# A change to a kernel

A Trainium2 kernel in raw Bass. Each change is traced through the code before it is run; then its result is given, and at the end why.

## The inputs

From the reference program:

~~~python
D_MODEL = 1024
BATCH = 1
SEQ = 256
DEPTH = 4
CHUNK = 64
QBLOCK = 128
ROPE_THETA = 10000.0
EPS = 1e-6
N_MIXERS = 3
N_A = (DEPTH + 2) // 3
N_B = (DEPTH + 1) // 3
N_C = DEPTH // 3
A_WIDTH = D_MODEL
CONV_WIDTH = 3
B_HEADS = 16
B_HEAD_DIM = 64
B_WIDTH = B_HEADS * B_HEAD_DIM
IDX_HEADS = 8
IDX_DIM = 64
IDX_ROPE_DIM = 32
TOPK_MAX = 256
B_IN_COLS = 4 * B_WIDTH + IDX_HEADS * IDX_DIM + IDX_DIM + IDX_HEADS
C_HEADS = 16
C_Q_LORA = 384
C_KV_LORA = 256
C_NOPE = 64
C_ROPE = 32
C_V = 64
C_QK = C_NOPE + C_ROPE
C_WIDTH = C_HEADS * C_V
C_IN_COLS = C_Q_LORA + C_KV_LORA + C_ROPE + C_WIDTH
DEPTH_2 = 2
N_MIXERS_2 = 2
EXPAND = 2
D_INNER = EXPAND * D_MODEL
POOL_WINDOWS = (2, 4, 8, 16)
N_POOL_GROUPS = len(POOL_WINDOWS)
POOL_GROUP_DIM = D_INNER // N_POOL_GROUPS
SB_HEADS = 16
SB_QK_DIM = 64
SB_V_DIM = D_INNER // SB_HEADS
SB_QK_WIDTH = SB_HEADS * SB_QK_DIM
Q_BLOCK = 128
RMS_EPS = 1e-6
N_POOL_LAYERS = (DEPTH_2 + 1) // 2
N_SB_LAYERS = DEPTH_2 // 2
def setup_inputs(seed=0):
    out = dict(first_inputs(seed))
    for name, value in second_inputs(seed + 1).items():
        if name != "x":
            out[name + "_2"] = value
    return out
def setup_inputs(seed=0):
    import zlib
    import numpy as np
    out = dict(_drawn_inputs(seed))
    spreads = {}
    factors = {'b_norm': 2.781,
     'b_q_norm': 8.0,
     'b_k_norm': 8.0,
     'c_norm': 8.0,
     'c_q_lat_norm': 8.0,
     'c_kv_lat_norm': 8.0,
     'c_q_norm': 8.0,
     'c_k_norm': 8.0,
     'norm_g_2': 4.042,
     'pool_scale_2': 7.192,
     'norm_f_2': 2.712}
    for name, (base, spread) in spreads.items():
        noise = np.random.default_rng([zlib.crc32(name.encode()), seed]).standard_normal(out[name].shape)
        drawn = base * np.exp(spread * noise) if base else spread * noise
        out[name] = __import__('jax').numpy.asarray(drawn.astype(out[name].dtype))
    for name, factor in factors.items():
        out[name] = (out[name] * factor).astype(out[name].dtype)
    return out
~~~

## The kernel

This version passes the check below. Parts that the changes do not touch are left out, as marked.

~~~python
from contextlib import ExitStack
import numpy as np
import concourse.bass as bass
from concourse import mybir
F32 = mybir.dt.float32
F32R = mybir.dt.float32r
I32 = mybir.dt.int32
ACT = mybir.ActivationFunctionType
ALU = mybir.AluOpType
ds = bass.ds
P = 128
D = 1024
T = 256
NK = D // P
NT = T // P
# ... lines 16 to 21 left out
HEADS = 16
W384 = 384
# ... lines 24 to 26 left out
A0, B0, C0, A1, P0, S0, END = 0, 10, 22, 36, 46, 62, 78
# ... lines 28 to 30 left out
C_ID, C_ONE, C_TRI, C_RB, C_RI, C_SEL1, C_SEL2, C_INV = 0, 128, 256, 384, 512, 640, 671, 701
C_IROW, C_COLS = 703, 751
# ... lines 33 to 60 left out
        self.eng, self.sem, self.n, self.reg, self.per = eng, sem, 0, None, 0
    def value(self):
        return self.n if self.reg is None else self.reg * self.per + self.n
    def link(self, ins):
        self.n += 1
        ins.then_inc(self.sem, 1)
        self.eng.wait_ge(self.sem, self.value())
# ... lines 68 to 71 left out
def build(nc, a, out):
    ctx = ExitStack()
    with ctx:
# ... lines 75 to 77 left out
        def put(name, shape, dt=F32):
            n = int(np.prod(shape[1:])) * 4
            offset = base[0]
            base[0] = (offset + n + 31) // 32 * 32
            return at(name, shape, dt, offset)
# ... lines 83 to 87 left out
        xh, xl = put("xh", [P, NK, T], F32R), put("xl", [P, NK, T], F32R)
# ... lines 89 to 93 left out
        arena = put("arena", [P, 48, T])
# ... lines 95 to 106 left out
        vB = at("vB", [P, NT, 1024], F32, arena_at + 16 * tile_bytes)
# ... lines 108 to 123 left out
        cst = put("cst", [P, C_COLS])
# ... lines 125 to 127 left out
        table = put("table", [P, 2, T])
        hf = put("hf", [P, 3, 2, NT * HEADS])
        nf = put("nf", [P, NT * HEADS])
        mask = put("mask", [P, W384])
        pick = put("pick", [P, W384])
        r = put("r", [P, T])
        r2 = put("r2", [P, T])
# ... lines 135 to 141 stand in the diff
        fh = at("fh", [HEADS, T], F32R, work_at + 16 * W384)
        fl = at("fl", [HEADS, T], F32R, work_at + 20 * W384)
        fac = put("fac", [P, 6, NT * HEADS])
        fq, nfq, fk, mean, scrap, cf = (fac[:, i, :] for i in range(6))
        RR, LMEAN, LFAC, LSCR, A96, B96, KR96 = 0, 6, 10, 14, 18, 20, 22
        ident16 = put("ident16", [HEADS, HEADS], F32R)
        ytmp = put("ytmp", [P, T])
        assert base[0] <= 229344, base[0]
        acc = ctx.enter_context(nc.psum_tensor("acc", [P, 4, 512], F32))
        aux = ctx.enter_context(nc.psum_tensor("aux", [P, 4, 512], F32))
        sems = {}
        def sem(name):
            if name not in sems:
                sems[name] = ctx.enter_context(nc.semaphore(name))
            return sems[name]
# ... lines 157 to 178 left out
        TOKEN_UNITS = (B0, B0 + 2, B0 + 3, B0 + 4, B0 + 5)
        TOKEN_TILES = (32, 0, 8, 4, 12)
# ... lines 181 to 187 stand in the diff
        for u in range(C0 + 4, C0 + 8):
            shapes[u] = (2, 512)
# ... lines 190 to 197 left out
        for first in (A0 + 8, B0 + 10, C0 + 12, A1 + 8):
            shapes[first] = shapes[first + 1] = (4, 1024)
        for first in (P0 + 12, S0 + 12):
            for u in range(first, first + 4):
                shapes[u] = (4, 1024)
        def unit_shape(u):
            return shapes.get(u, (8, 512))
# ... lines 205 to 210 stand in the diff
        def free_slot(eng, u):
            eng.wait_ge(lo_ready, 2 * u - 2)
        @block.sync
        def _(sp):
            def load(u, pieces):
                if u >= 2:
                    free_slot(sp, u)
                for dst, src in pieces:
                    sp.dma_start(dst, src).then_inc(landed[u % 2], 16)
            def slot(u, k, c):
                return raw[u % 2][:, 0:k * c].rearrange("p (k c) -> p k c", k=k)
            def rows(w, k0, k, c0, c):
# ... lines 223 to 231 left out
            def conv_layer(u0, j):
# ... lines 233 to 237 left out
                def whole(dst, f, signal):
                    to = dst[:, :].rearrange("p (k c) -> p k c", k=8)
                    for s in range(4):
                        sp.dma_start(to[:, :, s * P:s * P + P], src[s][:, :, f * P:f * P + P]).then_inc(signal, 16)
                def step(b, f, guard):
                    dst = slot(b, 8, 512)
                    if guard is not None:
                        sp.wait_ge(lo_ready, guard)
                    for s in range(4):
                        sp.dma_start(dst[:, :, s * P:s * P + P], src[s][:, :, ds(f * P, P)])\
                            .then_inc(landed[b], 16)
# ... lines 249 to 255 stand in the diff
                    step(1, 3, 4)
# ... lines 257 to 259 left out
                with sp.Fori(2 if u0 == 0 else 1, 4) as i:
                    for b in range(2):
                        step(b, i * 2 + b, i * 4 + 2 * (u0 + b) - 2)
# ... lines 263 to 268 stand in the diff
                    sp.dma_start(xrow[:, t, c], a["x"][0, t * P:(t + 1) * P, c]).then_inc(sem(f"x_in{half}"), 16)
            conv_layer(A0, 0)
            w = a["b_w_in"][0]
            for n, c in enumerate((4096, 4608, 0, 1024, 512, 1536, 2048, 3072, 2560, 3584)):
# ... lines 273 to 298 left out
            for t in range(NT):
                sp.wait_ge(sem("row_ready"), t + 1)
                sp.wait_ge(sem("row_ready_v"), t + 1)
                sp.dma_start(out[0, t * P:(t + 1) * P, :], yrow[:, t, :]).then_inc(sem("stored"), 16)
            sp.wait_ge(sem("stored"), 16 * NT)
        @block.scalar
        def _(act):
            me = Chain(act, sem("act_chain"))
            A = nc.scalar.activation
            def small_inputs(first):
                rows = ((G_A, "a_norm", 16), (G_CW, "a_conv_w", 48), (G_CB, "a_conv_b", 16), (G_B, "b_norm", 8),
                        (G_C, "c_norm", 8), (G_N2, "norm_g_2", 16), (G_NF, "norm_f_2", 8),
                        (G_QL, "c_q_lat_norm", 3), (G_KVL, "c_kv_lat_norm", 2))
                for col, name, c in rows[:1] if first else rows[1:]:
                    act.dma_start(grow[col:col + c, 0, :], a[name].rearrange("(n c) -> n c", c=P))\
                        .then_inc(sem("a_norm_in" if first else "grow_in"), 16)
# ... lines 315 to 330 left out
            def split_quarter(u, q):
                if q == 0:
                    act.wait_ge(landed[u % 2], 64 * (u // 2))
                    act.wait_ge(unit_done, u - 1)
                c = half_cut(u)[1] // 4
                ins = A(whi[u % 2][:, c * q:c * q + c], raw[u % 2][:, c * q:c * q + c], ACT.Copy)
                if q % 2:
                    ins.then_inc(hi_ready, 1)
            def split(u, part=(0, 1)):
                cut, end = half_cut(u)
                if 0 in part:
                    act.wait_ge(landed[u % 2], 64 * (u // 2))
                    if u >= 2:
                        act.wait_ge(unit_done, u - 1)
                    split_half(u % 2, 0, cut)
                if 1 in part:
                    split_half(u % 2, cut, end)
# ... lines 348 to 359 left out
            def root(m):
                act.wait_ge(sem("ms_ready"), m + 1)
                A(rT[:, 2:4], rT[:, 0:2], ACT.Sqrt).then_inc(sem("sd_ready"), 1)
            def y_high(count, dst, src):
                act.wait_ge(sem("y_ready"), count)
                A(dst, src, ACT.Copy).then_inc(sem("yh_ready"), 1)
            y_count = [0]
            def conv_layer(u0, m):
                cgS, zr, sz, yA = (arena[:, n, :] for n in (10, 12, 14, 17))
                def step(b, i, j, u):
                    act.wait_ge(unit_done, u + 1)
                    A(cgS, acc_tile(b, 1), ACT.Copy).then_inc(sem("cg_ready"), 1)
                    act.wait_ge(landed[b], i * 64 + 64 * (u0 // 2 + 1))
                    third = isinstance(u, int) and u == A0
                    split_half(b, 0, SLOT // 2, third)
                    act.wait_ge(sem("zr_ready"), ky + j + 1)
                    A(sz, zr, ACT.Silu).then_inc(sem("sz_ready"), 1)
                    split_half(b, SLOT // 2, SLOT, third)
                    act.wait_ge(sem("y_ready"), y0 + j + 1)
                    A(yh[:, ds(j, 1), :], yA, ACT.Copy).then_inc(sem("yh_ready"), 1)
                y0 = y_count[0]
                ky = 0 if m == 0 else 8
                for b in range(2):
                    step(b, 0, b, u0 + b)
                with act.Fori(1, 4) as i:
                    for b in range(2):
                        step(b, i, i * 2 + b, i * 2 + (u0 + b))
                y_count[0] += 8
                split(u0 + 10)
# ... lines 389 to 403 stand in the diff
            nc.scalar.preload_act_table_set("natural_log_exp_and_others")
            def take_heads(u, rows, squares, t, gain):
                act.wait_ge(unit_done, u + 1)
                src = acc[rows, 2 * (u % 2):2 * (u % 2) + 2, :].rearrange("p b (n t) -> p (b n) t", n=2)
                A(squares, src, ACT.Square)
                A(arena[rows, t:t + 4, :], src, ACT.Copy, scale=G[rows, gain:gain + 1]).then_inc(sem("qk_raw"), 1)
# ... lines 410 to 416 left out
            def token_raw(e):
                act.wait_ge(unit_done, TOKEN_UNITS[e] + 1)
                for j in (2 * e, 2 * e + 1):
                    if j >= 4:
                        act.wait_ge(sem("turned"), j - 3)
                    A(raw_slot(j), acc[:, 2 * (TOKEN_UNITS[e] % 2) + j % 2, :], ACT.Copy, scale=rT[:, 4 + j % 2:5 + j % 2])\
                        .then_inc(sem("tok_raw"), 1)
            def token_squares(e):
                for j in (2 * e, 2 * e + 1):
                    act.wait_ge(sem("tok_raw"), j + 1)
# ... lines 427 to 429 left out
            def token_out(e):
                for j in (2 * e, 2 * e + 1):
                    act.wait_ge(sem("turned"), j + 1)
                    t0, t = TOKEN_TILES[e], j % 2
                    A(arena[:, t0:t0 + 4, t * P:t * P + P], turned_bank(j).rearrange("p (n t) -> p n t", n=4), ACT.Copy)\
                        .then_inc(sem("tok_out"), 1)
# ... lines 436 to 444 left out
            A(kif[:, :], acc[0:72, 2, 0:T], ACT.Copy).then_inc(sem("ki_flat"), 1)
# ... lines 446 to 460 left out
            for h in range(8):
# ... lines 462 to 464 left out
                A(relu[h % 2][:, :], aux[:, h % 2, 0:W384], ACT.Relu).then_inc(sem("idx_relu"), 1)
# ... lines 466 to 481 left out
            token_out(2)
# ... lines 483 to 488 stand in the diff
                    A(v[:, t, 512 * n:512 * n + 512], acc[:, 2 * s + t, :], ACT.Copy,
                      scale=rT[:, 4 + t:5 + t]).then_inc(sem("v_ready"), 1)
            values(vB, B0 + 6, 0, 0)
# ... lines 492 to 507 stand in the diff
                        A(L[:, 0:P], L[:, 0:P], ACT.Exp, bias=st[:, 0:1], scale=neg[:, i:i + 1], accum_out=st[:, 2:3])\
                            .then_inc(sem("exp_ready"), 1)
                        A(L[:, P:W384], L[:, P:W384], ACT.Exp, bias=st[:, 1:2], scale=neg[:, HEADS + i:HEADS + i + 1],
                          accum_out=st[:, 3:4]).then_inc(sem("exp_ready"), 1)
                    if 2 <= i <= HEADS + 1:
                        h = i - 2
                        act.wait_ge(sem("pt_psum"), h0 + h + 1)
                        if h >= 2:
# ... lines 516 to 525 stand in the diff
            softmax_heads(0, None)
            split(C0)
# ... lines 528 to 551 left out
            for n in range(4):
# ... lines 553 to 558 left out
                ins.then_inc(sem("v_ready"), 1)
# ... lines 560 to 581 left out
            for i, (kind, g) in enumerate(POOL_UNITS):
                if kind == "x":
                    split(P0 + i + 2)
                elif kind == "z":
                    split(P0 + i + 2)
                    act.wait_ge(sem("z_raw"), 4 + g + 1)
# ... lines 588 to 611 left out
            for i in range(HEADS + 1):
# ... lines 613 to 624 left out
                if 1 <= i <= HEADS:
# ... lines 626 to 629 left out
                    A(work[:, 4 + h % 2, :], work[:, h % 2, :], ACT.Exp).then_inc(sem("a_ready"), 1)
# ... lines 631 to 646 left out
        def _(dve):
            me = Chain(dve, sem("dve_chain"))
            V = nc.vector
            TT, TS, STT = V.tensor_tensor, V.tensor_scalar, V.scalar_tensor_tensor
# ... lines 651 to 661 left out
            def split_quarter(u, q):
                if q % 2 == 0:
                    dve.wait_ge(hi_ready, 2 * u + 1 + q // 2)
                c = half_cut(u)[1] // 4
                c = slice(c * q, c * q + c)
                ins = TT(wlo[u % 2][:, c], raw[u % 2][:, c], whi[u % 2][:, c].bitcast(F32), ALU.subtract)
                if q % 2:
                    ins.then_inc(lo_ready, 1)
            def split(u, part=(0, 1)):
                cut, end = half_cut(u)
                if 0 in part:
                    dve.wait_ge(hi_ready, 2 * u + 1)
                    split_half(u % 2, 0, cut)
                if 1 in part:
                    dve.wait_ge(hi_ready, 2 * u + 2)
                    split_half(u % 2, cut, end)
            def renorm(m, gain):
                for c in range(5):
                    if c < 4:
# ... lines 681 to 684 left out
                        elif m:
                            dve.wait_ge(unit_done, (A0, B0, C0, A1, P0, S0, END)[m])
# ... lines 687 to 732 left out
            def take(u, t, name, scale=None, s=None):
                dve.wait_ge(unit_done, u + 1)
                for c in range(2):
                    src, dst = two(acc[:, 2 * (u % 2 if s is None else s) + c, :]), arena[:, t + 2 * c:t + 2 * c + 2, :]
                    if scale is None:
                        ins = TT(dst, src, rb, ALU.mult)
                    else:
                        ins = STT(dst, src, scale, rb, ALU.mult, ALU.mult)
                ins.then_inc(sem(name), 1)
# ... lines 742 to 751 left out
            def conv_layer(u0, j2, k):
# ... lines 753 to 756 left out
                def step(b, j, u):
# ... lines 758 to 772 left out
                    TT(yA, c1, g, ALU.mult).then_inc(sem("y_ready"), 1)
# ... lines 774 to 787 left out
            def rope_sin(rows, sin, n):
# ... lines 789 to 793 left out
                TT(sin_part[rot[0] % 2][rows, 0:n, :], src, by, ALU.mult).then_inc(sem("side_used"), 1)
# ... lines 795 to 829 left out
            def token_turn(e):
                for j in (2 * e, 2 * e + 1):
                    t, n = j % 2, 16 if e == 0 else 32
                    dve.wait_ge(sem("tok_raw"), j + 1)
# ... lines 834 to 846 left out
            def half_mean(g):
                dve.wait_ge(sem("square_used"), 4 * g + 4)
                TS(half_heads(0, g), half_heads(0, g), 1 / 64, EPS, ALU.mult, ALU.add).then_inc(sem("hmB_ready"), 1)
            def half_factor(g):
# ... lines 851 to 855 left out
                TS(nq, q, -1.0, None, ALU.mult).then_inc(sem("hfB_ready"), 1)
# ... lines 857 to 895 left out
            def top64(lo, hi):
# ... lines 897 to 901 left out
                TS(pick[:, lo:hi], s, (HIDDEN + TAKEN) / 2, NEG, ALU.is_gt, ALU.mult).then_inc(sem("picked"), 1)
# ... lines 903 to 908 left out
            top64(P, W384)
            split(B0 + 7, (0,))
            token_turn(4)
            token_sums(4)
# ... lines 913 to 918 stand in the diff
                dve.wait_ge(sem("yl_ready"), gate_n[0])
                TT(ytmp[:, :], o, arena[:, z0 + t, :], ALU.mult).then_inc(sem("y_ready"), 1)
                gate_n[0] += 1
            gate_n = [8]
            def softmax_heads(layer, bias, z0, last_out):
# ... lines 924 to 939 stand in the diff
                        me.link(ins)
                        by = f.rearrange("p (t h) -> p h t", t=NT)[:, i, :]
                        TT(st[:, 0:2], st[:, 0:2], by, ALU.mult).then_inc(sem("logits"), 1)
                    if 1 <= i <= HEADS:
                        h = i - 1
                        dve.wait_ge(sem("exp_ready"), 2 * (h0 + h) + 2)
                        L, st = logit_buf(h)
                        me.link(V.reciprocal(st[:, 2:4], st[:, 2:4]))
# ... lines 948 to 955 stand in the diff
                    if layer == 1 and 5 <= i < 9:
                        split_quarter(last_out, i - 5)
# ... lines 958 to 977 left out
            TS(arena[K4, 39, :], arena[K4, 38, :], G[K4, G_CK:G_CK + 1], None, ALU.mult).then_inc(sem("krg"), 1)
# ... lines 979 to 983 left out
            TS(cf[:, LMEAN:LMEAN + 4], cf[:, LMEAN:LMEAN + 4], EPS, None, ALU.add).then_inc(sem("lms_ready"), 1)
# ... lines 985 to 1041 left out
            def pool_y_low(g):
                dve.wait_ge(sem("yh_ready"), 32 + g + 1)
                rows = slice(4 * (g % 2), 4 * (g % 2) + 4)
# ... lines 1045 to 1047 left out
            for i, (kind, g) in enumerate(POOL_UNITS):
# ... lines 1049 to 1057 left out
                elif kind == "z":
# ... lines 1059 to 1064 left out
                    ins.then_inc(sem("z_raw"), 1)
                else:
# ... lines 1067 to 1071 left out
                    ins.then_inc(sem("y_ready"), 1)
# ... lines 1073 to 1092 left out
            for i in range(HEADS + 3):
                if 1 <= i <= HEADS:
# ... lines 1095 to 1097 left out
                    STT(l, work[:, h % 2, :], 0.0, l, ALU.max, ALU.add).then_inc(sem("sp_ready"), 1)
                if i < HEADS:
# ... lines 1100 to 1102 left out
                    TT(work[:, i % 2, :], aux[:, i % 2, 0:W384], mask[:, :], ALU.add).then_inc(sem("zs_ready"), 1)
# ... lines 1104 to 1114 left out
                if i >= 3:
# ... lines 1116 to 1119 left out
                    TT(ytmp[:, :], acc[:, h % 2, 0:T], arena[:, 32 + h, :], ALU.mult).then_inc(sem("y_ready"), 1)
# ... lines 1121 to 1133 left out
        def _(pool):
            TT, TS = nc.gpsimd.tensor_tensor, nc.gpsimd.tensor_scalar
# ... lines 1136 to 1148 left out
                pool.wait_ge(sem("yh_ready"), yl_n[0])
                TT(dst, src, high.bitcast(F32), ALU.subtract).then_inc(sem("yl_ready"), 1)
            def conv_layer(k):
                cgS, u0t, zr, bgr, sz, c1, g, yA = (arena[:, n, :] for n in (10, 11, 12, 13, 14, 15, 16, 17))
                if k == 1:
                    pool.wait_ge(sem("x_ready"), 13)
                    pool.dma_start(count[:, :], a["counts"].broadcast_to([P, 4 * T])).then_inc(sem("count_in"), 16)
                me.link(nc.gpsimd.memset(upad[:, 0:2], 0.0))
                pool.wait_ge(sem("r2_ready"), k + 1)
                y0 = yl_n[0]
                with pool.Fori(0, 8) as j:
                    pool.wait_ge(sem("u0_ready"), j + (8 * k + 1))
                    TT(upad[:, 2:T + 2], u0t, r2[:, :], ALU.mult).then_inc(sem("u_ready"), 1)
                    pool.wait_ge(sem("acc_free"), j + (8 * k + 1))
                    pool.wait_ge(sem("sz_ready"), j + (8 * k + 1))
                    TT(g, bgr, sz, ALU.mult).then_inc(sem("gate_ready"), 1)
                    pool.wait_ge(sem("yh_ready"), j + (y0 + 1))
                    TT(yl[:, ds(j, 1), :], yA, yh[:, ds(j, 1), :].bitcast(F32), ALU.subtract)\
# ... lines 1167 to 1174 stand in the diff
                    w_ = turned(s)
                    me.link(TS(k_, ang, float(1 / (2 * np.pi)), quarter, ALU.mult, ALU.add))
                    me.link(TS(k_, k_, MAGIC, None, ALU.add))
                    me.link(TS(k_, k_, MAGIC, None, ALU.subtract))
                    src = ang
                    for part in TWO_PI:
                        me.link(TS(part_, k_, -part, None, ALU.mult))
                        me.link(TT(w_, src, part_, ALU.add))
                        src = w_
                    if quarter:
                        me.link(TS(w_, w_, float(np.pi / 2), None, ALU.add))
                    TS(w_, w_, -PI_SAFE, PI_SAFE, ALU.max, ALU.min).then_inc(sem("angle_ready"), 1)
# ... lines 1187 to 1190 left out
                TT(arena[:, 0, :], arena[:, 0, :], arena[:, 1, :], ALU.add).then_inc(sem("sq_sum"), 1)
            for t in range(NT):
# ... lines 1193 to 1200 stand in the diff
            TS(gain_b[:, 2:4, :], gain_b[:, 0:2, :], -1.0, None, ALU.mult).then_inc(sem("gain_neg"), 1)
            pool.wait_ge(sem("gain_neg"), 1)
            pool.wait_ge(sem("trig_ready"), 2)
            cosB, sinB, cosI, sinI = trig[:, 0, :, 0:32], trig[:, 1, :, 0:32], trig[:, 0, :, 32:48], trig[:, 1, :, 32:48]
            for n in range(2):
                for half in range(2):
                    c, other = slice(32 * half, 32 * half + 32), slice(32 - 32 * half, 64 - 32 * half)
# ... lines 1208 to 1210 left out
            for half in range(2):
                c = slice(16 * half, 16 * half + 16)
# ... lines 1213 to 1218 stand in the diff
                e, t = j // 2, j % 2
                pool.wait_ge(sem("tok_turn"), j + 1)
# ... lines 1221 to 1239 left out
            def rope(tiles, cos, rows, use):
# ... lines 1241 to 1245 left out
                TT(tiles, tiles, sin_part[n % 2][rows, 0:tiles.shape[1], :], ALU.add).then_inc(sem("rope_done"), 1)
                rope_n[0] += 1
            ALL, K4, Q4 = slice(0, P), slice(64, 96), slice(0, 96)
            def y_parts(hi, lo):
                pool.wait_ge(sem("y_ready"), yl_n[0] + 1)
                nc.gpsimd.tensor_copy(hi, ytmp[:, :]).then_inc(sem("yh_ready"), 1)
                y_low(lo, ytmp[:, :], hi)
# ... lines 1253 to 1258 stand in the diff
            pool.wait_ge(sem("rope_done"), 1)
            nc.gpsimd.tensor_copy(arena[K4, 16:32, :], arena[K4, 39:40, :].broadcast_to([32, 16, T]))\
                .then_inc(sem("kr_spread"), 1)
            for n in range(8):
                rope(arena[K4, 2 * n:2 * n + 2, :], table[:, 0, :], K4, 1 + n + (4 if n >= 6 else 0))
# ... lines 1264 to 1296 left out
        def _(pe):
            def mm(out_, lhsT, rhs, start, stop=False):
                return nc.tensor.matmul(out_, lhsT, rhs, start=start, stop=stop, skip_group_check=True)
# ... lines 1300 to 1306 left out
            def unit(u, tiles, h, l, before=None, k0=0, first=True, part=None):
                K, C = unit_shape(u)
                wh, wl = w_view(u, K, C)
                ka, kn = part or (0, K)
                for k in range(ka, ka + kn):
                    if u < 2 and k % 4 == 0:
                        pe.wait_ge(sem("first_lo"), 2 * u + k // 4 + 1)
                    if u < 2 and k % 4 == 2:
                        pe.wait_ge(lo_ready, 2 * u + k // 4 + 1)
                    if u >= 2 and k == 0:
                        pe.wait_ge(lo_ready, 2 * u + 1)
                    if u >= 2 and k == (K + 1) // 2:
                        pe.wait_ge(lo_ready, 2 * u + 2)
                    if before:
                        before(k)
                    for n, (o, c, m) in enumerate(tiles):
                        ins = three(o, wh[:, k, c:c + m], wl[:, k, c:c + m], h[:, k0 + k, :], l[:, k0 + k, :],
                                    first and k == 0 and n % 2 == 0)
                if ka + kn == K:
                    ins.then_inc(unit_done, 1)
            def in_tiles(s):
                return [(acc_tile(s, n), P * n, P) for n in range(4)]
            def x_wait(m):
                def before(k):
                    pe.wait_ge(sem("xl_ready"), 8 * m + k + 1)
                    if k == 6 and m == 0:
                        transpose_parameters()
                        pe.wait_ge(sem("cst_in"), 16)
# ... lines 1335 to 1355 left out
            def out_unit(u, k0, h, l, wait, first):
                unit(u, [(aux_tile(n), P * n, P) for n in range(NK)], h, l, wait, k0=k0, first=first)
# ... lines 1358 to 1388 left out
            def conv_layer(u0, m, k, y0):
                unit(u0, in_tiles(0), xh, xl, x_wait(m))
                square_sums(m)
                unit(u0 + 1, in_tiles(1), xh, xl, spread_late(m))
                whv, wlv = zip(*(w_view(b, 8, 512) for b in range(2)))
                with pe.Fori(1, 4) as i:
                    for b in range(2):
                        pe.wait_ge(sem("acc_free"), i * 2 + (8 * k + b - 1))
                        for kt in range(8):
                            if kt in (0, 4):
                                pe.wait_ge(lo_ready, i * 4 + (2 * (u0 + b) + 1 + kt // 4))
                            for n in range(4):
                                ins = three(acc_tile(b, n), whv[b][:, kt, P * n:P * n + P],
                                            wlv[b][:, kt, P * n:P * n + P], xh[:, kt, :], xl[:, kt, :],
                                            kt == 0 and n % 2 == 0)
                        ins.then_inc(unit_done, 1)
                out_pair(u0 + 8, y0)
            conv_layer(A0, 0, 0, 0)
            def token_unit(u, before=None, part=(0, 8)):
                k_, c_ = unit_shape(u)
                wh, wl = w_view(u, k_, c_)
                for k in range(part[0], part[0] + part[1]):
                    if k in (0, 4):
                        pe.wait_ge(lo_ready, 2 * u + 1 + k // 4)
                    if before:
                        before(k)
                    for t in range(NT):
                        tok = slice(t * P, t * P + P)
                        ins = three(acc[:, 2 * (u % 2) + t, 0:c_], xh[:, k, tok], xl[:, k, tok], wh[:, k, :],
                                    wl[:, k, :], k == 0)
                if sum(part) == 8:
                    ins.then_inc(unit_done, 1)
            def turn_tokens(e):
                for j in (2 * e, 2 * e + 1):
# ... lines 1423 to 1425 left out
                        pe.wait_ge(sem("tok_out"), j if j >= 9 else j - 1)
                    for n in range(4):
                        ins = nc.tensor.transpose(o[:, P * n:P * n + P], raw_slot(j)[:, P * n:P * n + P], ident)
                    ins.then_inc(sem("turned"), 1)
# ... lines 1430 to 1434 left out
            token_unit(B0, x_wait(1))
# ... lines 1436 to 1476 left out
            def taken(name, count):
                pe.wait_ge(sem(name), count)
# ... lines 1479 to 1495 left out
            def index_scores(h):
# ... lines 1497 to 1501 left out
                t, rows = 32 + h // 2, slice(64 * (h % 2), 64 * (h % 2) + 64)
                o = aux[:, h % 2, :]
                mm(o[:, 0:P], arena[rows, t, 0:P], arena[rows, 36, 0:P], True)
                mm(o[:, P:W384], arena[rows, t, P:T], arena[rows, 36, :], True).then_inc(sem("idx_s"), 1)
            def turn_at(at):
                def before(k):
                    if k in at:
                        turn_tokens(at[k])
                return before
            taken("tok_raw", 2)
            token_unit(B0 + 2, ki_rows)
            taken("ki_raw", 2)
            token_unit(B0 + 3, ki_turn)
            taken("tok_raw", 4)
            token_unit(B0 + 4, index_scores)
# ... lines 1517 to 1523 stand in the diff
                    if k in (0, 4):
                        pe.wait_ge(lo_ready, 2 * u + 1 + k // 4)
                    for t in range(NT):
                        tok = slice(t * P, t * P + P)
                        ins = three(acc[:, 2 * s + t, :], xh[:, k, tok], xl[:, k, tok], wh[:, k, :],
                                    wl[:, k, :], k == 0)
# ... lines 1530 to 1551 stand in the diff
                    pe.wait_ge(lo_ready, 2 * (B0 + 10) + 1 + k // 2)
                pe.wait_ge(sem("yl_ready"), 8 + k + 1)
                for n in range(4):
                    c = slice(512 * half + P * n, 512 * half + P * n + P)
                    ins = three(sparse_out_tile(4 * half + n), wh[:, k, c], wl[:, k, c], yh[:, k, :], yl[:, k, :],
                                k == 0 and n % 2 == 0)
                if k == 3 and half == 1:
                    ins.then_inc(unit_done, 1)
# ... lines 1560 to 1582 stand in the diff
                                pe.wait_ge(sem("pt_ready"), h - 1)
                            for n in range(3):
                                ins = nc.tensor.transpose(aux[:, 2 + h % 2, n * P:n * P + P],
# ... lines 1586 to 1607 stand in the diff
                u = B0 + 11
                wh, wl = w_view(u, 4, 1024)
# ... lines 1610 to 1618 left out
            def softmax_heads(layer, q, k, v):
                h0 = HEADS * layer
                for i in range(HEADS + 3):
                    if i < HEADS:
                        if i >= 2:
                            pe.wait_ge(sem("logits"), h0 + i - 1)
                        o, qh, kh = aux[:, i % 2, :], q(i), k(i)
                        mm(o[:, 0:P], qh[:, 0:P], kh[:, 0:P], True)
                        mm(o[:, P:W384], qh[:, P:T], kh, True).then_inc(sem("s_psum"), 1)
                    if 2 <= i <= HEADS + 1:
                        h = i - 2
                        pe.wait_ge(sem("p_ready"), h0 + h + 1)
                        if h >= 2:
                            pe.wait_ge(sem("pt_ready"), h0 + h - 1)
# ... lines 1633 to 1635 left out
                        ins.then_inc(sem("pt_psum"), 1)
                    if i >= 3:
                        h = i - 3
                        t, rows = h // 2, slice(64 * (h % 2), 64 * (h % 2) + 64)
                        pe.wait_ge(sem("pt_ready"), h0 + h + 1)
                        if h >= 4 and h % 2 == 0:
                            pe.wait_ge(sem("y_ready"), 8 + 8 * layer + t - 1)
                        o, PT = acc[rows, t % 2, :], work[:, 2 + h % 2, :]
                        mm(o[:, 0:T], v[:, 0, 64 * h:64 * h + 64], PT[:, 0:T], True)
                        mm(o[:, P:T], v[:, 1, 64 * h:64 * h + 64], PT[:, T:W384], False).then_inc(sem("pv_done"), 1)
# ... lines 1646 to 1650 left out
            unit(C0, in_tiles(0), xh, xl, x_wait(2))
# ... lines 1652 to 1751 left out
            unit(S0, in_tiles(0), xh, xl, x_wait(5))
# ... lines 1753 to 1763 left out
            for i in range(HEADS + 2):
                if i < HEADS:
# ... lines 1766 to 1769 left out
                    mm(o[:, T:W384], kh[:, P:T], qh[:, P:T], True).then_inc(sem("z_psum"), 1)
                if 1 <= i <= HEADS:
# ... lines 1772 to 1775 left out
                    o, sp = aux[:, 2 + h % 2, :], work[:, 2 + h % 2, :]
                    mm(o[:, 0:T], tri, sp[:, 0:T], True)
                    mm(o[:, P:T], ones, sp[:, T:W384], False)
                    mm(o[:, T:W384], tri, sp[:, T:W384], False).then_inc(sem("c_psum"), 1)
# ... lines 1780 to 1788 left out
                if i >= 2:
                    h = i - 2
                    pe.wait_ge(sem("a_ready"), h + 1)
                    pe.wait_ge(sem("v_ready"), 8 + 2 * (h // 4 + 1))
                    if h >= 2:
                        pe.wait_ge(sem("y_ready"), 36 + h - 1)
# ... lines 1795 to 1805 left out
            pe.wait_ge(sem("y_ready"), 52)
# ... lines 1807 to 1834 left out
~~~

## The check

Each version is built for the chip and then run in the instruction-level simulator with its race detector on. The run must end, and the outputs must be finite and agree with the reference within bounds. A version can fail by a data race, a semaphore race, a deadlock, NaN or inf, wrong values, a read of memory that it has not written, or a refusal by the build. The simulator fills memory that was never written with NaN and refuses most reads of bytes that still belong to an earlier tile. The race detector takes semaphore waits and drains, with what follows from them, as order. Queue order serves between TensorE's matmuls and transposes, except in the row-tile case below; on another engine it does not order a compute instruction's write after an earlier compute instruction's read, whatever the distance. It also counts as data races, when nothing orders them, two engines on one PSUM bank and 32-partition quadrant, reads included; two matmuls from different row tiles of one tiling mode into one bank and quadrant; and two Pool instructions in which different Q7 cores both read or both write the same 16 partitions, the cores being counted from each operand's start partition. A wait on an engine's compute instruction covers its earlier compute instructions. Most reads of SBUF or PSUM bytes last written under another tensor's name are refused, padding included.

## Change 1, to the kernel above

~~~diff
--- before.py
+++ after.py
@@ -135,7 +135,7 @@
         rT = put("rT", [P, 8])
         wi = put("wi", [P, NT, 8])
         top8 = put("top8", [P, 8])
-        stat = put("stat", [P, 3, 4])
+        stat = put("stat", [P, 4, 4])
         work_at = base[0]
         work = put("work", [P, 6, W384])
         sin_part = [at(f"sin_part{i}", [P, 2, T], F32, work_at + 8 * T * i) for i in range(2)]
@@ -181,7 +181,7 @@
         def turned_bank(j):
             return aux[:, 2 + j % 2, :] if j < 8 else acc[:, 1, :]
         def logit_buf(h):
-            return work[:, (0, 1, 4)[h % 3], :], stat[:, h % 3, :]
+            return work[:, (0, 1, 4, 5)[h % 4], :], stat[:, h % 4, :]
         def aux_tile(n):
             return aux[:, n // 2, (n % 2) * T:(n % 2) * T + T]
         shapes = {B0 + 1: (8, 72), C0 + 2: (8, 160)}
@@ -205,6 +205,7 @@
         def half_cut(u):
             k, c = unit_shape(u)
             return (k + 1) // 2 * c, k * c
+        SPARSE_SPLITS = {first + q: (u, q) for first, u in ((2, B0 + 9), (8, B0 + 10), (12, B0 + 11)) for q in range(4)}
         FILLERS = (("v", 1), ("z", 1), ("z", 2), ("v", 2), ("z", 3), ("v", 3))
         FILL = [(f, 4 * half, 4) for f in range(6) for half in range(2)]
         FILLED = (2, 4, 6, 8, 10, 12)
@@ -249,7 +250,7 @@
                 if u0 == 0:
                     for k in range(8):
                         first_tile(0, k).then_inc(sem(f"first_in{k // 2}"), 16)
-                    sp.dma_start(cst[:, P:C_COLS], a["constants"][:, P:C_COLS]).then_inc(sem("cst_in"), 16)
+                    sp.dma_start(cst[:, P:C_INV], a["constants"][:, P:C_INV]).then_inc(sem("cst_in"), 16)
                     for k in range(8):
                         first_tile(1, k).then_inc(sem(f"second_in{k // 2}"), 16)
                     whole(raw_third, 2, landed[0])
@@ -263,6 +264,7 @@
                 for h in range(2):
                     plain(u0 + 8 + h, a["a_w_out"][j], 4 * h, 0)
             sp.dma_start(ident, a["constants"][:, C_ID:C_ID + P]).then_inc(sem("ident_in"), 16)
+            sp.dma_start(cst[:, C_INV:C_COLS], a["constants"][:, C_INV:C_COLS]).then_inc(sem("inv_in"), 16)
             for half in range(2):
                 c = slice(512 * half, 512 * half + 512)
                 for t in range(NT):
@@ -389,15 +391,15 @@
             renorm(0, G_A)
             for q in range(4):
                 first_quarter(1, q)
-            root(0)
             act.wait_ge(sem("angle_ready"), 2)
             for s in range(2):
                 A(trig[:, s, :, :], work[:, 2 + s, 0:96].rearrange("p (t c) -> p t c", t=NT), ACT.Sin)\
                     .then_inc(sem("trig_ready"), 1)
+            root(0)
+            conv_layer(A0, 0)
             act.wait_ge(sem("angle_ready"), 4)
             for s in range(2):
                 A(table[:, s, :], work[:, s, 0:T], ACT.Sin).then_inc(sem("table_ready"), 1)
-            conv_layer(A0, 0)
             renorm(1, G_B)
             split(B0 + 1)
             root(1)
@@ -483,6 +485,7 @@
             split(B0 + 7, (1,))
             half_root(1)
             token_out(3)
+            split(B0 + 8)
             def values(v, u, n, s):
                 act.wait_ge(unit_done, u + 1)
                 for t in range(NT):
@@ -492,16 +495,17 @@
             def silu(t, n, count):
                 act.wait_ge(sem("z_raw"), count)
                 A(arena[:, t:t + n, :], arena[:, t:t + n, :], ACT.Silu).then_inc(sem("z_ready"), 1)
+            silu(24, 4, 1)
             def softmax_heads(layer, last_out):
                 nc.scalar.preload_act_table_set("natural_log_exp_and_others")
                 h0 = HEADS * layer
                 neg = nf if layer == 0 else nfq
                 y_count[0] += 8
                 for i in range(HEADS + 2):
+                    if layer == 0 and i == 4:
+                        values(vB, B0 + 8, 1, 1)
                     if layer == 0 and i == 2:
                         token_out(4)
-                    if layer == 0 and i == 8:
-                        values(vB, B0 + 8, 1, 1)
                     if i < HEADS:
                         L, st = logit_buf(i)
                         act.wait_ge(sem("logits"), h0 + i + 1)
@@ -516,10 +520,10 @@
                             act.wait_ge(sem("pv_done"), h0 + h - 1)
                         A(work[:, 2 + h % 2, :], aux[:, 2 + h % 2, 0:W384], ACT.Copy)\
                             .then_inc(sem("pt_ready"), 1)
-                    if layer == 0 and i < HEADS:
-                        split_quarter(B0 + 8 + i // 4, i % 4)
-                    if layer == 0 and i in (4, 12):
-                        silu(24 if i == 4 else 28, 4, 1 if i == 4 else 2)
+                    if layer == 0 and i in SPARSE_SPLITS:
+                        split_quarter(*SPARSE_SPLITS[i])
+                    if layer == 0 and i == 11:
+                        silu(28, 4, 2)
                         nc.scalar.preload_act_table_set("natural_log_exp_and_others")
                     if layer == 1 and 3 <= i < 7:
                         split_quarter(last_out, i - 3)
@@ -913,6 +917,8 @@
             half_mean(1)
             split(B0 + 7, (1,))
             half_factor(1)
+            split(B0 + 8)
+            take(B0 + 7, 24, "z_raw")
             def gate(t, z0, o, n, gates):
                 dve.wait_ge(sem("pv_done"), n)
                 dve.wait_ge(sem("z_ready"), gates)
@@ -924,16 +930,16 @@
                 h0 = HEADS * layer
                 f = fqB if layer == 0 else fq
                 for i in range(HEADS + 4):
-                    if layer == 0 and i in (4, 12):
-                        take(B0 + (7 if i == 4 else 9), 24 if i == 4 else 28, "z_raw")
+                    if layer == 0 and i == 10:
+                        take(B0 + 9, 28, "z_raw")
                     if layer == 0 and i >= 5 and i % 2:
                         t = (i - 5) // 2
                         gate(t, z0, acc[:, 0, T * (t % 2):T * (t % 2) + T], h0 + 2 * t + 2, 1 + t // 4)
                     if i < HEADS:
                         (L, st), S = logit_buf(i), aux[:, i % 2, :]
                         dve.wait_ge(sem("s_psum"), h0 + i + 1)
-                        if i >= 3:
-                            dve.wait_ge(sem("pt_psum"), h0 + i - 2)
+                        if i >= 4:
+                            dve.wait_ge(sem("pt_psum"), h0 + i - 3)
                         for n, (lo, hi) in enumerate(((0, P), (P, W384))):
                             ins = V.tensor_tensor_reduce(L[:, lo:hi], S[:, lo:hi], bias[:, lo:hi], -1.0, 3.0e38,
                                                          ALU.add, ALU.min, st[:, n:n + 1])
@@ -948,8 +954,8 @@
                         for n, (lo, hi) in enumerate(((0, P), (P, W384))):
                             ins = TS(L[:, lo:hi], L[:, lo:hi], st[:, 2 + n:3 + n], None, ALU.mult)
                         ins.then_inc(sem("p_ready"), 1)
-                    if layer == 0 and 2 <= i < HEADS + 2:
-                        split_quarter(B0 + 8 + (i - 2) // 4, (i - 2) % 4)
+                    if layer == 0 and i - 2 in SPARSE_SPLITS:
+                        split_quarter(*SPARSE_SPLITS[i - 2])
                     if layer == 1 and i >= 5 and i % 2:
                         t = (i - 5) // 2
                         gate(t, z0, acc[:, t % 2, 0:T], h0 + 2 * t + 2, 4)
@@ -1167,8 +1173,7 @@
                         .then_inc(sem("yl_ready"), 1)
                 yl_n[0] += 8
             pool.wait_ge(sem("pos_in"), 48)
-            pool.wait_ge(sem("cst_in"), 16)
-            me.link(nc.gpsimd.tensor_copy(arena[:, 24, :], table[:, 1, :].bitcast(I32)))
+            pool.wait_ge(sem("inv_in"), 16)
             me.link(nc.gpsimd.tensor_copy(pos_f[:, :], pos_i[:, :]))
             def angles(ang, k_, part_, turned):
                 for s, quarter in ((0, 0.25), (1, 0.0)):
@@ -1193,8 +1198,6 @@
                 me.link(TS(ang[:, 0, t, :], cst[:, C_IROW:C_IROW + 48], pos_f[:, t:t + 1], None, ALU.mult))
             angles(ang[:, 0, :, :], ang[:, 1, :, :], ang[:, 2, :, :],
                    lambda s: work[:, 2 + s, 0:96].rearrange("p (t c) -> p t c", t=NT))
-            me.link(TS(arena[:, 25, :], arena[:, 24, :], cst[:, C_INV + 1:C_INV + 2], None, ALU.mult))
-            angles(arena[:, 25, :], arena[:, 26, :], arena[:, 27, :], lambda s: work[:, s, 0:T])
             def by_token(ap):
                 return ap.rearrange("p (t c) -> p t c", t=1).broadcast_to([P, NT, ap.shape[1]])
             pool.wait_ge(sem("gain_in"), 32)
@@ -1213,6 +1216,9 @@
                 nc.gpsimd.tensor_copy(idx_tab[:, 0, :, c], cosI).then_inc(sem("tab_ready"), 1)
                 TS(idx_tab[:, 1, :, c], sinI, 1.0 if half else -1.0, None, ALU.mult).then_inc(sem("tab_ready"), 1)
             conv_layer(0)
+            me.link(nc.gpsimd.tensor_copy(arena[:, 24, :], table[:, 1, :].bitcast(I32)))
+            me.link(TS(arena[:, 25, :], arena[:, 24, :], cst[:, C_INV + 1:C_INV + 2], None, ALU.mult))
+            angles(arena[:, 25, :], arena[:, 26, :], arena[:, 27, :], lambda s: work[:, s, 0:T])
             token_squares(1)
             pool.wait_ge(sem("tab_ready"), 12)
             def token_rope(j):
@@ -1253,6 +1259,7 @@
             def attention_low():
                 for t in range(NK):
                     y_parts(yh[:, t, :], yl[:, t, :])
+            pool.wait_ge(sem("turned"), 10)
             attention_low()
             token_squares(2)
             rope(arena[K4, 39:40, :], table[:, 0, :], K4, 0)
@@ -1517,7 +1524,9 @@
             taken("tok_raw", 6)
             token_unit(B0 + 5, turn_at({2: 1}))
             taken("tok_raw", 8)
-            token_unit(B0 + 6, turn_at({2: 2, 6: 3}))
+            token_unit(B0 + 6, turn_at({4: 2}))
+            taken("tok_raw", 10)
+            unit(B0 + 7, in_tiles(1), xh, xl, turn_at({4: 3}))
             def v_unit(u, s, k0=0, kn=8):
                 wh, wl = w_view(u, 8, 512)
                 for k in range(k0, k0 + kn):
@@ -1530,22 +1539,18 @@
                 if k0 + kn == 8:
                     ins.then_inc(unit_done, 1)
             def sparse_filler(f):
-                part = (2 * (f % 4), 2)
-                if f == 0:
-                    taken("tok_raw", 10)
-                if f == 4:
-                    taken("z_raw", 1)
-                if f == 8:
-                    taken("v_ready", 4)
-                if f < 12:
-                    if f // 4 == 1:
-                        v_unit(B0 + 8, 1, *part)
-                    else:
-                        unit(B0 + 7 + f // 4, in_tiles(1), xh, xl, part=part)
-                if 13 <= f < 17:
-                    if f == 13:
+                if f < 4:
+                    if f == 0:
+                        taken("z_raw", 1)
+                    v_unit(B0 + 8, 1, 2 * f, 2)
+                if 6 <= f < 10:
+                    if f == 6:
+                        taken("v_ready", 4)
+                    unit(B0 + 9, in_tiles(1), xh, xl, part=(2 * (f - 6), 2))
+                if f in (12, 13, 15, 16):
+                    if f == 12:
                         taken("z_raw", 2)
-                    sparse_out(f - 13, 0)
+                    sparse_out((12, 13, 15, 16).index(f), 0)
             def sparse_out(k, half):
                 wh, wl = w_view(B0 + 10, 4, 1024)
                 if k % 2 == 0:
@@ -1560,23 +1565,34 @@
             def sparse_out_tile(n):
                 return acc_tile(1, n) if n < 4 else aux_tile(n - 4)
             def sparse_heads(q, k, v):
-                for j in range(HEADS // 2 + 1):
+                for j in range(HEADS // 2 + 2):
                     if j < HEADS // 2:
                         if j:
                             pe.wait_ge(sem("logits"), 2 * j)
                         if j == 4:
                             taken("tok_out", 10)
-                        for c, e in ((0, P), (P, T)):
-                            for i in (2 * j, 2 * j + 1):
-                                to, keys = (c, e) if c == 0 else (P, W384), e
-                                ins = mm(aux[:, i % 2, to[0]:to[1]], q(i)[:, c:e], k(i)[:, 0:keys], True)
-                                if c:
-                                    ins.then_inc(sem("s_psum"), 1)
+                        for i in (2 * j, 2 * j + 1):
+                            mm(aux[:, i % 2, 0:P], q(i)[:, 0:P], k(i)[:, 0:P], True)
+                        for i in (2 * j, 2 * j + 1):
+                            mm(aux[:, i % 2, P:W384], q(i)[:, P:T], k(i), True).then_inc(sem("s_psum"), 1)
+                    if j >= 2:
+                        t = j - 2
+                        pe.wait_ge(sem("pt_ready"), 2 * t + 2)
+                        if t:
+                            pe.wait_ge(sem("y_ready"), 8 + t)
+                        if t in (0, 4):
+                            taken("v_ready", 2 + t // 2)
+                        for n, (c, p) in enumerate(((0, slice(0, T)), (P, slice(T, W384)))):
+                            for h in (2 * t, 2 * t + 1):
+                                o = acc[64 * (h % 2):64 * (h % 2) + 64, 0, T * (t % 2):T * (t % 2) + T]
+                                ins = mm(o[:, c:T], v[:, n, 64 * h:64 * h + 64], work[:, 2 + h % 2, p], n == 0)
+                                if n:
+                                    ins.then_inc(sem("pv_done"), 1)
                     sparse_filler(2 * j)
-                    if j == 0:
+                    if j == 1:
                         taken("v_ready", 2)
                         turn_tokens(4)
-                    if j:
+                    if 1 <= j <= HEADS // 2:
                         for h in (2 * j - 2, 2 * j - 1):
                             pe.wait_ge(sem("p_ready"), h + 1)
                             if h >= 2:
@@ -1586,22 +1602,6 @@
                                                           logit_buf(h)[0][:, n * P:n * P + P], ident)
                             ins.then_inc(sem("pt_psum"), 1)
                     sparse_filler(2 * j + 1)
-                    if j:
-                        t = j - 1
-                        pe.wait_ge(sem("pt_ready"), 2 * t + 2)
-                        if t:
-                            pe.wait_ge(sem("y_ready"), 8 + t)
-                        if t in (0, 4):
-                            taken("v_ready", 2 + t // 2)
-                        for n in range(2):
-                            for h in (2 * t, 2 * t + 1):
-                                rows = slice(64 * (h % 2), 64 * (h % 2) + 64)
-                                o, PT = acc[rows, 0, T * (t % 2):T * (t % 2) + T], work[:, 2 + h % 2, :]
-                                if n == 0:
-                                    mm(o[:, 0:T], v[:, 0, 64 * h:64 * h + 64], PT[:, 0:T], True)
-                                else:
-                                    mm(o[:, P:T], v[:, 1, 64 * h:64 * h + 64], PT[:, T:W384], False)\
-                                        .then_inc(sem("pv_done"), 1)
             def sparse_last_out():
                 for k in range(4):
                     sparse_out(k, 1)
~~~

### Trace

1. Hunks in order.
- `stat` goes from three to four slots; `logit_buf` adds `work[:, 5]` and uses h % 4.
- `SPARSE_SPLITS`: quarters of B0+9, B0+10, B0+11 at i = 2–5, 8–11, 12–15.
- sync: `cst` DMA cut at C_INV; columns 701–750 load under a new semaphore `inv_in`.
- ACT: `root(0)` follows the trig sines; the table sines follow `conv_layer(A0, 0)`; `split(B0 + 8)` and `silu(24, 4, 1)` come before the heads; `values(vB, B0 + 8, 1, 1)` at i = 4; second silu at i = 11.
- DVE: `split(B0 + 8)` and `take(B0 + 7, 24)` come before the heads, `take(B0 + 9, 28)` at i = 10, and the `pt_psum` wait is i − 3.
- Pool: `inv_in` replaces `cst_in`; the second `angles` follows `conv_layer(0)`; a `turned` ≥ 10 wait is added.
- PE: `turn_tokens(2)` and `(3)` move, B0+7 becomes a whole unit, fillers are renumbered, PV moves to the next trip, and `turn_tokens(4)` goes to j = 1.

2. Space. `stat` was 48 bytes, rounded to 64, and is now 64. Every later offset stays put.

3. `fh` and `fl` start at 16·W384 and 20·W384, the bytes of `work[:, 4]` and `work[:, 5]`. Does the new logit slot meet a live `fl`? Their writes and reads are left out. DVE first writes slot 5 at i = 3, after `s_psum` h0 + 4, which covers earlier PE reads. The transposes read through `logit_buf(h)[0]`, the name DVE wrote.

4. Ring of four. DVE at i overwrites head i − 4's slot, which PE finished at `pt_psum` h0 + i − 3, the awaited value. i = 4 waits for 1, i = 15 for 12. The `stat` row's last uses precede `p_ready`, which precedes that transpose.

5. Constants. Pool reads `C_IROW` (703–750) and C_INV + 1 (702), both inside the new DMA. `inv_in` reaches 16 from one DMA, issued ahead of `conv_layer(A0, 0)`. Uses of column 701 elsewhere are not printed.

6. Does delaying the table deadlock? ACT waits for `angle_ready` 2 before `root(0)`; Pool needs only `pos_in` and `inv_in` for those. Pool then takes `trig_ready` 2, runs its conv loop, and raises 3 and 4, for which ACT waits after its own conv loop. Pool copies `table[:, 1, :]` before those increments, so ACT's overwrite is ordered. The links run through the `arena` 24–27 chain. Conv tiles are 10–17. Whether hidden renorm code touches `work` 0–1 or tiles 24–27 just then is not shown.

7. B0+6 and B0+7. `turn_tokens(2)` at k = 4 of B0+6 now follows `lo_ready` 34. `tok_raw` 9 and 10 wait for `turned` 5 and 6, which that turn supplies; PE takes `tok_raw` 10 afterwards. Banks acc 2–3, last filled by B0+5, are then free for B0+7. Its k = 4 needs `lo_ready` 36: DVE's `split(B0 + 7, (1,))`, fed by ACT before `token_out(3)`. Then `turn_tokens(3)` feeds `token_out(3)`. No cycle appears in the printed order.

8. B0+8 early. ACT's split waits for `unit_done` 17, B0+6 finished, so weight slot 0 is free; the raw load waits for `lo_ready` 34. DVE splits it, then `take(B0 + 7)` waits for `unit_done` 18. PE reaches 18 without B0+8. `z_raw` 1 releases silu and filler 0. Tiles 24–27 lie outside `vB` (16–23), token tiles 0–15 and 32–35, and key tile 36.

9. First trips. j = 0: S of heads 0 and 1, then B0+8 k = 0–3. j = 1: `logits` 2, S of 2 and 3, k = 4–5, `v_ready` 2, `turn_tokens(4)`. ACT's `token_out(4)` at i = 2 waits for `turned` 9; nothing PE needs first comes from ACT's i = 2. `tok_out` 9 then releases j = 9 in acc bank 1. Heads 0 and 1 are transposed at `p_ready` 2, and filler 3 raises `unit_done` 19, so ACT's i = 4 values proceed.

10. Could DVE write `work` 0, 1 or 4 before `turn_tokens(4)` has read its source? Slot 4 at i = 2 is no longer behind it. `raw_slot` is left out. Four slots of 512 floats need 8192 bytes, and `work` from its third row holds only 6144; slots 0 and 1 were already writable before the turn. No overlap is shown. The Pool wait `turned` ≥ 10 guards yh/yl and cannot block, since PE turns at j = 1.

11. PV. At j = 2, t = 0 waits for `pt_ready` 2 (ACT i = 3). The new slices match the old: n = 0 takes `o[:, 0:T]` and `work` 0:T with start; n = 1 takes `o[:, P:T]` and T:W384 without. The Trainium skill says `first_mm` clears the bank's bits over the written quadrants; t's pairs finish before the next start, and the two heads occupy different quadrants. `y_ready` 8 + t keeps PE off bank 0 until the previous gate's read is over.

12. Middle trip. B0+9: ACT quarters at i = 2–5, DVE at 4–7, giving `lo_ready` 39 at i = 5 and 40 at i = 7. PE's filler 6 (j = 3) needs 39 and `v_ready` 4; filler 8 (j = 4) needs 40. Before them, PV t = 1 needs `y_ready` 9 from DVE's i = 5 gate, which needs `pv_done` 2 from j = 2. Filler 9 raises `unit_done` 20 after `p_ready` 8 (DVE i = 8), so `take(B0 + 9)` at i = 10 is released.

13. B0+10: `lo_ready` 41 at i = 11, 42 at i = 13. Filler 12 (j = 6) needs 41, `z_raw` 2 and `yl_ready` 9; filler 15 (j = 7) needs 42 and `yl_ready` 11. PE has already issued S 12–13 and 14–15 respectively, so DVE reaches both. Gate t = 4 (i = 13) needs `z_ready` 2 from ACT i = 11, which needs `pt_psum` 10 of j = 5.

14. Last trips. j = 8 transposes heads 14 and 15; j = 9 does PV t = 7 on `pt_ready` 16 (ACT i = 17) and `y_ready` 15 (gate 6, i = 17). Gate 7 at i = 19 takes `pv_done` 16. B0+11 finishes at DVE i = 17, inside the 20 trips. The half-1 output into aux 0–1 follows `p_ready` 16, which covers DVE's reads of the logits.

15. Weighing. The slot, semaphore and bank counts close throughout. The riskiest new access is DVE's early write of `work[:, 5]`, closed for reuse by `pt_psum` h0 + i − 3; hidden aliases of `work` and of tiles 24–27 remain as residual data-race risk. The forecast is a pass.

Verdict before the run: it passes the check (chance of passing: 75 in 100).

### Result

The version passed the check. It also gave the right result on a Trainium2 chip.

## Why change 1 passed

A near version failed with a data race:

~~~text
RaceCondition: Single-core race (core 0)
WRITE(yh_58) without proper synchronization with prior op READ(sqy_61) which is PE instruction #1518, but this WRITE is only synchronized with PE instructions through #1517.
Prior Instruction I-5417 :  PE Matmult wait:S[tok_out]>=7 out=[dt.float32@acc_set+512:[[2048, 128], [1, 128]]] in=[dt.float32@cst_95_set:[[751, 128], [1, 128]], dt.float32@sqy_61_set:[[4096, 128], [1, 128]]] start_tensor_calc=True stop_tensor_calc=True is_transpose=True tile_size=(128, 128) tile_position=(0, 0) 
[cut]
~~~

From that version to this one:

~~~diff
--- before.py
+++ after.py
@@ -505,5 +505,5 @@
                     if layer == 0 and i == 4:
                         values(vB, B0 + 8, 1, 1)
-                    if layer == 0 and i == 5:
+                    if layer == 0 and i == 2:
                         token_out(4)
                     if i < HEADS:
@@ -1260,4 +1260,5 @@
                 for t in range(NK):
                     y_parts(yh[:, t, :], yl[:, t, :])
+            pool.wait_ge(sem("turned"), 10)
             attention_low()
             token_squares(2)
@@ -1589,5 +1590,6 @@
                                     ins.then_inc(sem("pv_done"), 1)
                     sparse_filler(2 * j)
-                    if j == 2:
+                    if j == 1:
+                        taken("v_ready", 2)
                         turn_tokens(4)
                     if 1 <= j <= HEADS // 2:
~~~

The place most easily broken is the last token turn. `turn_tokens(4)` reads its source through `raw_slot(j)`, and Pool later writes `yh[:, t, :]` in `attention_low()`. The message names a WRITE to `yh_58` against a READ of `sqy_61`, so those bytes are shared; the declarations are not printed.

In the near version the turn came at `j == 2`, after the PV of t = 0. That PV raises `pv_done` to 2, which releases the DVE gate, `y_ready` 9, and Pool's first write. Everything Pool knew of PE ended at that PV, likely #1517. The unordered read, #1518 (I-5417), waits for `tok_out` >= 7, writes bank 1 of `acc` and is a transpose, so it is the first of j = 8.

Two lines now order it. The turn runs at `j == 1`, ahead of the PV, so `pv_done` covers it under the check's rule that a wait on an engine's compute instruction covers its earlier compute instructions. `pool.wait_ge(sem("turned"), 10)` also orders Pool after all ten turns. Either line alone was not run. The earlier kernel turned at `j == 0`, also before any PV.

`token_out(4)` at `i == 2` goes with the earlier turn: at `i == 5`, ACT would first need `pt_psum` from transposes that PE issues after the turn, a circular wait (not run).

The trace in hindsight. The forecast was right. Step 10 decided it: it saw that `turned` >= 10 guards `yh` and cannot block, but gave it one clause and did not notice that PE order at j = 1 orders the same pair. Step 15 ranked `work[:, 5]` riskiest instead. Step 10's exclusion of `work` rested on a guess of four slots with `raw_slot` left out; the message places the j = 8 source in `sqy_61`. The pass settles for the simulator the doubts left in steps 3, 5, 6 and 10: `fl`, column 701, tiles 24–27 and the slot aliases.

To carry over. When a reader of a scratch buffer moves later on one engine, check whether the semaphore that releases the next writer of those bytes is raised by a compute instruction after that reader, or whether a wait on the reader itself was added.
